# A change to a kernel

A Trainium2 kernel in Tile. Each change is traced through the code before it is run; then its result is given, and at the end why.

## The inputs

From the reference program:

~~~python
D_MODEL = 1024
BATCH = 1
SEQ = 512
DEPTH = 2
CHUNK = 64
Q_BLOCK = 128
N_MEM = 256
N_A_LAYERS = DEPTH // 2
N_B_LAYERS = DEPTH - N_A_LAYERS
EPS = 1e-6
M_HEADS = 4
M_HEAD_DIM = D_MODEL // M_HEADS
M_WIDTH = M_HEADS * M_HEAD_DIM
CONV_W = 4
B_HEADS = 8
QK_NOPE = 128
QK_ROPE = 64
QK_HEAD = QK_NOPE + QK_ROPE
V_HEAD = 128
B_WIDTH = B_HEADS * V_HEAD
Q_LORA = 384
KV_LORA = 256
ROPE_THETA = 10000.0
MEM_HEADS = 4
MEM_HEAD_DIM = 128
MEM_WIDTH = MEM_HEADS * MEM_HEAD_DIM
A_IN = 2 * M_WIDTH + 3 * M_WIDTH + 2 * M_HEADS + 2 * MEM_WIDTH
B_IN = Q_LORA + B_WIDTH + 2 * MEM_WIDTH
A_MIX = M_WIDTH + MEM_WIDTH
B_MIX = B_WIDTH + MEM_WIDTH
kernel_name = "yoco_mlstm_mla_memory_trunk"
~~~

The reference program's inputs, by name, type and shape:

~~~text
x: float32 [1, 512, 1024]
mem: float32 [1, 256, 1024]
positions: int32 [1, 512]
a_norm: float32 [1, 1024]
a_w_in: float32 [1, 1024, 6152]
a_conv_w: float32 [1, 4, 2048]
a_conv_b: float32 [1, 2048]
a_ig_bias: float32 [1, 4]
a_fg_bias: float32 [1, 4]
a_h_norm: float32 [1, 1024]
a_w_out: float32 [1, 1536, 1024]
b_norm: float32 [1, 1024]
b_w_in: float32 [1, 1024, 2432]
b_q_lat_norm: float32 [1, 384]
b_w_q_up: float32 [1, 384, 1536]
b_q_gain: float32 [1, 192]
b_w_out: float32 [1, 1536, 1024]
kv_norm: float32 [1024]
w_kv_a: float32 [1024, 320]
kv_lat_norm: float32 [256]
w_kv_b: float32 [256, 2048]
k_gain: float32 [192]
mem_norm: float32 [1024]
mem_w_kv: float32 [2, 1024, 1024]
mem_q_gain: float32 [2, 128]
mem_k_gain: float32 [2, 128]
~~~

## The kernel

This version passes the check below. Parts that the changes do not touch are left out, as marked.

~~~python
from contextlib import ExitStack
import concourse.bass as bass
import concourse.tile as tile
from concourse import mybir
from concourse._compat import with_exitstack
from concourse.masks import make_identity
F32 = mybir.dt.float32
F32R = mybir.dt.float32r
I32 = mybir.dt.int32
BF16 = mybir.dt.bfloat16
AF = mybir.ActivationFunctionType
ALU = mybir.AluOpType
AX = mybir.AxisListType
P = 128
S = 512
NT = 4
D = 1024
KT = 8
NM = 256
EPS = 1e-6
_PV = {}
_n = 0
for _name, _w in (("an", 8), ("bn", 8), ("kvn", 8), ("mn", 8), ("cw", 64), ("cb", 16), ("hn", 8),
                  ("qlg", 3), ("kvlg", 2), ("mqg", 2), ("mkg", 2), ("qgn", 1), ("kgn", 1), ("gb", 1),
                  ("qgr", 64), ("kgr", 64), ("inv", 32)):
    _PV[_name] = _n
    _n += _w
NPV = _n
NS2 = 7
ROUND = 1.5 * 2.0 ** 23
TURN = (5.112087819725275e-08, 3.2437010161333668e-12, -2.4743378162384033e-05, -1.0299422801979132e-09)
TWO_PI = (6.283203125, -1.7881393432617188e-05, 6.357301909411278e-08)
PI = 3.1415925
def weave(main, side, n=1):
    for _ in main:
        for _ in range(n):
            next(side, None)
    for _ in side:
        pass
def chain(*gens):
    for g in gens:
        yield from g
def drain(g):
    for _ in g:
        pass
@with_exitstack
def trunk(ctx: ExitStack, tc: tile.TileContext, pv_d, pos_d, x_d, memT_d, wmem_d, wg_d, wa_d, woa_d,
          wkva_d, wql_d, wb_d, wkvb_d, wqup_d, wob_d, out_d):
    nc = tc.nc
    V, A, G, PE = nc.vector, nc.scalar, nc.gpsimd, nc.tensor
    cp = ctx.enter_context(tc.tile_pool(name="cp", bufs=1))
    wp = ctx.enter_context(tc.tile_pool(name="wp", bufs=1))
    sp = ctx.enter_context(tc.tile_pool(name="sp", bufs=1))
    dp = ctx.enter_context(tc.tile_pool(name="dp", bufs=1, space=bass.MemoryType.DRAM))
    pp = ctx.enter_context(tc.tile_pool(name="pp", bufs=1, space=bass.MemoryType.PSUM))
    cnt = [0]
    def nm(s):
        cnt[0] += 1
        return f"{s}_{cnt[0]}"
    def st(shape, tag, bufs=1, dt=F32):
        return sp.tile(shape, dt, tag=tag, bufs=bufs, name=nm(tag))
    def tiny(shape, dt=F32):
        return sp.tile(shape, dt, tag="tiny", bufs=40, name=nm("tiny"))
    def s2(shape=(P, 512)):
        return st(list(shape), "s2", NS2)
    def acc(shape=(P, 512)):
        return pp.tile(list(shape), F32, tag="acc", bufs=4, name=nm("acc"))
    def att(shape=(P, 512)):
        return pp.tile(list(shape), F32, tag="att", bufs=2, name=nm("att"))
    def tps(shape=(P, 512)):
        return pp.tile(list(shape), F32, tag="tp", bufs=2, name=nm("tp"))
    pv = cp.tile([P, NPV], F32, name="pv")
    pos = cp.tile([P, NT], I32, name="pos")
    ident = cp.tile([P, P], F32, name="ident")
    mhalf = cp.tile([P, 16], F32, name="mhalf")
    one = cp.tile([P, 1], F32, name="one")
# ... lines 77 to 79 left out
    warm = cp.tile([P, 1], F32, name="warm")
    A.activation(warm, one, AF.Exp)
    def col(name, i=0):
        o = _PV[name] + i
        return pv[:, o:o + 1]
    def split(hi, lo, src, scale=None):
        if scale is None:
            A.activation(hi, src, AF.Copy)
            V.tensor_tensor(out=lo, in0=src, in1=hi.bitcast(F32), op=ALU.subtract)
        else:
            A.activation(hi, src, AF.Identity, scale=scale)
            V.scalar_tensor_tensor(out=lo, in0=src, scalar=scale, in1=hi.bitcast(F32),
                                   op0=ALU.mult, op1=ALU.subtract)
    def load(src, nk, ncol, gain=None, pieces=1):
        n = nk * ncol
        raw = wp.tile([P, 1024], F32, tag="wr", bufs=2, name=nm("wr"))
        hi = wp.tile([P, 1024], F32R, tag="wh", bufs=2, name=nm("wh"))
        lo = wp.tile([P, 1024], F32R, tag="wl", bufs=2, name=nm("wl"))
        nc.sync.dma_start(raw[:, :n], src)
        r3 = raw[:, :n].rearrange("p (k c) -> p k c", k=nk)
        if gain is not None:
            G.tensor_tensor(out=r3, in0=r3, in1=gain.unsqueeze(2).broadcast_to([P, nk, ncol]), op=ALU.mult)
        for i in range(pieces):
            ps_ = slice(i * n // pieces, (i + 1) * n // pieces)
            split(hi[:, ps_], lo[:, ps_], raw[:, ps_])
        return (hi[:, :n].rearrange("p (k c) -> p k c", k=nk), lo[:, :n].rearrange("p (k c) -> p k c", k=nk))
    def prod(items, start, stop):
        left = {}
        for it in items:
            left[id(it[0])] = left.get(id(it[0]), 0) + 1
        seen = set()
        for ps, a_, w_, lhs in items:
            for x in a_:
                PE.matmul(ps, x if lhs else w_[0], w_[0] if lhs else x,
                          start=start and id(ps) not in seen, stop=False)
                seen.add(id(ps))
        for ps, a_, w_, lhs in items:
            left[id(ps)] -= 1
            PE.matmul(ps, a_[0] if lhs else w_[1], w_[1] if lhs else a_[0], start=False,
                      stop=stop and left[id(ps)] == 0)
    def prod_tok(pss, act, w, nk, k0, first, last, done=None):
        n = len(pss)
        step = 1 if last else 2
        for t0 in range(0, n, step):
# ... lines 124 to 127 left out
            if step == 2 or t0 % 2 == 1:
                yield
    def sub(pair, *idx):
        return (pair[0][idx], pair[1][idx])
    def rpow(out, ss, mul, add, n):
        t = tiny([P, n])
        G.tensor_scalar(t, ss, mul, add, op0=ALU.mult, op1=ALU.add)
        G.tensor_tensor(out=out, in0=t, in1=mhalf[:, :n], op=ALU.pow)
    def sqsum(src, accum, scale=1.0):
        j = st([P, 512], "junk", 1, BF16)
        A.activation(j[:, :src.shape[-1]], src, AF.Square, scale=scale, accum_out=accum)
    def proj_T(w, hT, ps):
        for k in range(0, KT, 4):
            prod([(ps, sub(hT, slice(None), j), sub(w, slice(None), j), False) for j in range(k, k + 4)],
                 k == 0, k == 4)
            yield
    def rows(hT, k, t):
        return sub(hT, slice(None), k, slice(t * P, (t + 1) * P))
    def silu2(out, src, t=None):
        t = s2() if t is None else t
        A.activation(t, src, AF.Tanh, scale=0.5)
        V.scalar_tensor_tensor(out=out, in0=t, scalar=1.0, in1=src, op0=ALU.add, op1=ALU.mult)
    rs_mem = cp.tile([P, 2], F32, name="rs_mem")
    gg = cp.tile([P, 3], F32, name="gg")
# ... lines 152 to 170 left out
        def tok(k, t):
            i = (slice(None), k % 4, slice(t * P, (t + 1) * P))
            return his[k // 4][i], los[k // 4][i]
# ... lines 174 to 182 left out
    def mem_kv(l, mT, mkT, mv, preload=None):
        for half in range(2):
# ... lines 185 to 188 left out
            if half == 0:
# ... lines 190 to 199 left out
                for t in range(2):
                    for h in range(4):
                        hs = slice(h * P, (h + 1) * P)
                        V.tensor_scalar(mks[t][:, hs], mks[t][:, hs], r[:, t, h:h + 1], None, op0=ALU.mult)
            else:
                for t in range(2):
                    A.activation(mv[:, t], pss[t], AF.Identity, scale=rs_mem[:, t:t + 1])
                for t in range(2):
                    tp = tps([P, 4, P])
                    for h in range(4):
                        PE.transpose(tp[:, h], mks[t][:, h * P:(h + 1) * P], ident)
                    A.activation(mkT[:, :, t * P:(t + 1) * P], tp, AF.Identity, scale=gg[:, l:l + 1])
    def mem_proj(w_d, hT, gain, tag, mu):
        mq = [st([P, 2, S], tag[0], tag[1]) for _ in range(4)]
        sz = mq[1::2]
        mq = mq[0::2]
        rq = st([P, NT, 4], "rq", 1)
        ss = tiny([P, NT, 4])
        mu.extend((mq, sz, rq))
        pss = [acc() for _ in range(NT)]
        for c in range(4):
            w = load(w_d[c], 2, 512, None if gain is None else pv[:, _PV[gain] + 2 * c:_PV[gain] + 2 * c + 2])
            yield from prod_tok(pss, lambda k, t: rows(hT, k, t), w, 2, 2 * c, c == 0, c == 3)
        qs = []
        for t in range(NT):
            q = s2()
            qs.append(q)
            A.activation(q, pss[t], AF.Copy)
            for h in range(4):
                sqsum(q[:, h * P:(h + 1) * P], ss[:, t, h:h + 1])
        rpow(rq.rearrange("p a b -> p (a b)"), ss.rearrange("p a b -> p (a b)"), 1.0, P * EPS, 16)
        for c in range(4):
            w = load(w_d[4 + c], KT, P, None if gain is None else pv[:, _PV[gain]:_PV[gain] + KT])
            ps = acc()
            yield from proj_T(w, hT, ps)
            silu2(sz[c // 2][:, c % 2], ps)
            tp = tps([P, 4, P])
            for h in range(4):
                PE.transpose(tp[:, h], qs[c][:, h * P:(h + 1) * P], ident)
            for j in range(2):
                V.tensor_copy(mq[j][:, :, c * P:(c + 1) * P], tp[:, 2 * j:2 * j + 2])
            yield
    def softmax_rows(ps, n, rq, ncol):
        mx = tiny([P, n])
        V.tensor_reduce(mx, ps, axis=AX.X, op=ALU.max)
        nb = tiny([P, n])
        V.scalar_tensor_tensor(out=nb, in0=mx, scalar=-1.0, in1=rq, op0=ALU.mult, op1=ALU.mult)
        pr = s2([P, 512])
        p3 = pr[:, :n * ncol].rearrange("p (a b) -> p a b", a=n)
        sm = tiny([P, n])
        for j in range(n):
            A.activation(p3[:, j], ps[:, j], AF.Exp, bias=nb[:, j:j + 1], scale=rq[:, j:j + 1],
                         accum_out=sm[:, j:j + 1])
        V.reciprocal(sm, sm)
        for j in range(n):
            V.tensor_scalar(p3[:, j], p3[:, j], sm[:, j:j + 1], None, op0=ALU.mult)
        return p3
    def gate_out(yT, row, ps, sz):
        y = s2()
        V.scalar_tensor_tensor(out=y, in0=ps, scalar=0.5, in1=sz, op0=ALU.mult, op1=ALU.mult)
        split(yT[0][:, row], yT[1][:, row], y)
    def mem_attn(mu, mkT, mv, yT):
        mq, sz, rq = mu
        prs, pTs = {}, {}
        def scores(h):
            prs[h] = []
            for j in range(2):
                ps = att([P, 2, 256])
                for t in range(2):
                    tt = 2 * j + t
                    PE.matmul(ps[:, t], mq[h // 2][:, h % 2, tt * P:(tt + 1) * P], mkT[:, h], start=True, stop=True)
                prs[h].append(softmax_rows(ps, 2, rq[:, 2 * j:2 * j + 2, h], 256))
        def trans(h):
            pT = st([P, 2, S], "s4", 2)
            for kt in range(2):
                tp = tps()
                for t in range(NT):
                    PE.transpose(tp[:, t * P:(t + 1) * P], prs[h][t // 2][:, t % 2, kt * P:(kt + 1) * P], ident)
                if kt == 0:
                    A.activation(pT[:, kt], tp, AF.Copy)
                else:
                    V.tensor_copy(pT[:, kt], tp)
            pTs[h] = pT
        def values(h):
            ps = att()
            for kt in range(2):
                PE.matmul(ps, mv[:, kt, h * P:(h + 1) * P], pTs[h][:, kt], start=kt == 0, stop=kt == 1)
            gate_out(yT, 8 + h, ps, sz[h // 2][:, h % 2])
        for i in range(6):
            if 0 <= i - 1 < 4:
                trans(i - 1)
            if i < 4:
                scores(i)
            if 0 <= i - 2 < 4:
                values(i - 2)
            yield
    def load_x(src, eng):
        xs = []
        for half in range(2):
            ts = []
            for j in range(2):
                t_ = st([P, 2, 512], "u4", 5)
                eng.dma_start(t_, src[j * 256:(j + 1) * 256, half * 512:(half + 1) * 512]
                              .rearrange("(t p) c -> p t c", p=P))
                ts += [t_[:, 0], t_[:, 1]]
            xs.append(ts)
        return xs
    def out_proj(w_d, yT, done):
        for half in range(2):
            pss = [acc() for _ in range(NT)]
            for c in range(6):
                w = load(w_d[half * 6 + c], 2, 512)
                yield from prod_tok(pss, lambda k, t: rows(yT, (8, 9, 10, 11, 0, 1, 2, 3, 4, 5, 6, 7)[k], t), w, 2, 2 * c,
                                    c == 0, c == 5, lambda t, ps: done(half, t, ps))
    A.dma_start(pv, pv_d)
    A.dma_start(pos, pos_d)
    tabs = cp.tile([P, 4, NT, 64], F32, name="tabs")
    def rope_tables():
# ... lines 318 to 325 left out
        def rnd(out, src, mag=1.0):
            V.tensor_scalar(out, src, ROUND * mag, ROUND * mag, op0=ALU.add, op1=ALU.subtract)
        def tt(out, x, y, op):
            V.tensor_tensor(out=out, in0=x, in1=y, op=op)
        def fma(out, x, c, y):
            V.scalar_tensor_tensor(out=out, in0=x, scalar=c, in1=y, op0=ALU.mult, op1=ALU.add)
# ... lines 332 to 335 left out
        V.tensor_scalar(t1, a0, TURN[0], None, op0=ALU.mult)
# ... lines 337 to 339 left out
        V.tensor_scalar(t1, a1, TURN[2], None, op0=ALU.mult)
# ... lines 341 to 346 left out
        def reduce():
            V.tensor_scalar(t1, r, 0.15915494309189535, None, op0=ALU.mult)
            rnd(t1, t1)
            for c in TWO_PI:
                fma(r, t1, -c, r)
# ... lines 352 to 360 left out
        cs = t2.rearrange("p (a b) -> p a b", a=NT)
        for i, gname in enumerate(("qgr", "kgr")):
            o = _PV[gname]
            g1 = pv[:, o:o + 32].unsqueeze(1).broadcast_to([P, NT, 32])
            g2 = pv[:, o + 32:o + 64].unsqueeze(1).broadcast_to([P, NT, 32])
            tt(tabs[:, 2 * i, :, 0:32], cs, g1, ALU.mult)
            tt(tabs[:, 2 * i, :, 32:64], cs, g2, ALU.mult)
            V.tensor_scalar(a1, t1, -1.0, None, op0=ALU.mult)
            tt(tabs[:, 2 * i + 1, :, 0:32], a1.rearrange("p (a b) -> p a b", a=NT), g2, ALU.mult)
            tt(tabs[:, 2 * i + 1, :, 32:64], sn, g1, ALU.mult)
    def new_mkv():
        return st([P, 4, NM], "mkT"), st([P, 2, 512], "mv")
    V.tensor_tensor(out=gg[:, 0:2], in0=pv[:, _PV["mqg"]:_PV["mqg"] + 2],
                    in1=pv[:, _PV["mkg"]:_PV["mkg"] + 2], op=ALU.mult)
    V.tensor_tensor(out=gg[:, 2:3], in0=col("qgn"), in1=col("kgn"), op=ALU.mult)
    pre = {}
    def early(q):
        if q < 2:
            pre[q] = load(wmem_d[0, q], 2, 512, pieces=2)
    mT, mnorm = load_memT(True, early)
    mkT, mv = new_mkv()
    hT = (st([P, KT, S], "hTh", 1, F32R), st([P, KT, S], "hTl", 1, F32R))
    yT = (st([P, 12, S], "yTh", 1, F32R), st([P, 12, S], "yTl", 1, F32R))
    def x_prep(xs, hT):
        rs = tiny([P, NT])
        sa = tiny([P, 2, NT])
        for half in range(2):
            for t in range(NT):
                if t % 2:
                    j = st([P, 512], "junk", 1, BF16)
                    V.scalar_tensor_tensor(out=j, in0=xs[half][t], scalar=1.0, in1=xs[half][t], op0=ALU.mult,
                                           op1=ALU.mult, accum_out=sa[:, half, t:t + 1])
                else:
                    sqsum(xs[half][t], sa[:, half, t:t + 1])
        V.tensor_tensor(out=sa[:, 0], in0=sa[:, 0], in1=sa[:, 1], op=ALU.add)
        rpow(rs, sa[:, 0], 1.0 / D, EPS, NT)
        for half in range(2):
# ... lines 398 to 410 left out
    for _ in range(3):
        next(kv0)
    mnorm()
    next(xp)
    weave(kv0, xp)
    bcol = cp.tile([P, NT, 4, 4], F32, name="bcol")
    em = cp.tile([P, NT, 4], F32, name="em")
    m4 = st([P, S], "m4")
    def gates():
        w = load(wg_d, KT, 36)
        ps = acc([36, S])
        prod([(ps, sub(hT, slice(None), k), sub(w, slice(None), k), False) for k in range(KT)], True, True)
        gw = st([36, 2, S], "s4", 2)
        fr = gw[32:36, 0]
        e = gw[32:36, 1]
        A.activation(fr, ps[32:36], AF.Identity, bias=pv[32:36, _PV["gb"]:_PV["gb"] + 1])
        A.activation(e, fr, AF.Abs)
        A.activation(e, e, AF.Exp, scale=-1.0)
        A.activation(e, e, AF.Ln, bias=one[32:36])
        lf = s2([4, S])
        V.scalar_tensor_tensor(out=lf, in0=fr, scalar=0.0, in1=e, op0=ALU.min, op1=ALU.subtract)
# ... lines 432 to 437 left out
        V.tensor_tensor_scan(b, mask, lf, 0.0, op0=ALU.mult, op1=ALU.add)
        R = s2([P, S])
        V.memset(R, 0.0)
        V.tensor_tensor(out=R[0:4], in0=ir, in1=b, op=ALU.subtract)
        b3 = b.rearrange("p (a b) -> p a b", a=NT)
        T = tiny([4, 3, 4])
        V.tensor_copy(T[:, 0], b3[:, :, P - 1])
        V.tensor_tensor(out=T[:, 1, 0:3], in0=T[:, 0, 0:3], in1=T[:, 0, 1:4], op=ALU.add)
        V.tensor_tensor(out=T[:, 2, 0:2], in0=T[:, 1, 0:2], in1=T[:, 0, 2:4], op=ALU.add)
# ... lines 447 to 456 left out
        V.scalar_tensor_tensor(out=lf, in0=b, scalar=-1.0, in1=ir, op0=ALU.mult, op1=ALU.subtract)
        V.tensor_scalar(lf, lf, 85.0, None, op0=ALU.min)
        tp = tps([P, NT, P])
# ... lines 460 to 463 left out
        tp = tps([P, NT, 4])
# ... lines 465 to 469 left out
    def a_qk(h):
        i0 = 8 + 20 * (h // 2) + 12 * (h % 2)
        for name in "qk":
            heads[h][name] = st([P, 2, S], "qk", 4)
        for i in range(4):
            w = load(wa_d[i0 + i], KT, P)
            ps = acc()
            yield from proj_T(w, hT, ps)
            j = (8 if i >= 2 else 0) + 2 * h + i % 2
            raw = s2()
            A.activation(raw, ps, AF.Copy)
            u = s2()
            V.tensor_scalar(u, raw, col("cw", 48 + j), col("cb", j), op0=ALU.mult, op1=ALU.add)
            for d in range(1, 4):
                V.scalar_tensor_tensor(out=u[:, d:], in0=raw[:, :S - d], scalar=col("cw", (3 - d) * 16 + j),
                                       in1=u[:, d:], op0=ALU.mult, op1=ALU.add)
            silu2(heads[h]["qk"[i // 2]][:, i % 2], u, raw)
            yield
    def tok_proj(i0, evac):
        pss = [acc() for _ in range(NT)]
        for c in range(4):
            w = load(wa_d[i0 + c], 2, 512)
            yield from prod_tok(pss, lambda k, t: rows(hT, k, t), w, 2, 2 * c, c == 0, c == 3, evac)
    def a_v(pr):
        vs = []
        for j in range(2):
            v = st([P, NT, 258], "v", 2)
            G.memset(v[:, :, 256:258], 1.0)
            heads[2 * pr + j]["v"] = v
            vs.append(v)
        def evac(t, ps):
            for j in range(2):
                A.activation(vs[j][:, t, 0:256], ps[:, j * 256:(j + 1) * 256], AF.Copy)
        return tok_proj(12 + 20 * pr, evac)
    def a_oz(h):
        gt = st([P, NT, 256], ("gt", "z4")[h % 2])
        heads[h]["g"] = gt
        def evac(t, ps):
            th = s2()
            A.activation(th, ps, AF.Tanh, scale=0.5)
            V.scalar_tensor_tensor(out=th[:, 256:], in0=th[:, 256:], scalar=1.0, in1=ps[:, 256:],
                                   op0=ALU.add, op1=ALU.mult)
            V.scalar_tensor_tensor(out=gt[:, t], in0=th[:, :256], scalar=1.0, in1=th[:, 256:],
                                   op0=ALU.add, op1=ALU.mult)
        return tok_proj(8 + 20 * (h // 2) + (8, 16)[h % 2], evac)
    OFF = (0, 512, 896, 1152)
    def blk(c, i):
        o = OFF[c] + (i - c) * P
        return slice(o, o + P)
    def a_attn(h):
        q, k, v, gt = (heads[h][n] for n in "qkvg")
        mb = s2()
        G.partition_broadcast(mb, m4[32 * h:32 * h + 1, :])
        e = st([P, 1280], "e", 1)
        for c in range(NT):
            dg = e[:, blk(c, c)]
            G.tensor_scalar(dg, mb[:, c * P:(c + 1) * P], -1.0, bcol[:, c, 0, h:h + 1], op0=ALU.mult, op1=ALU.add)
            G.affine_select(dg, dg, pattern=[[1, P]], compare_op=ALU.is_ge, fill=-1.0e5, base=0,
                            channel_multiplier=-1)
            A.activation(dg, dg, AF.Exp)
            for i in range(c + 1, NT):
                A.activation(e[:, blk(c, i)], mb[:, i * P:(i + 1) * P], AF.Exp, bias=bcol[:, c, i - c, h:h + 1],
                             scale=-1.0)
        for c in range(NT):
            n = (NT - c) * P
            ps = att()
            for d in range(2):
                PE.matmul(ps[:, :n], k[:, d, c * P:(c + 1) * P], q[:, d, c * P:], start=d == 0, stop=d == 1)
            es = e[:, OFF[c]:OFF[c] + n]
            V.scalar_tensor_tensor(out=es, in0=ps[:, :n], scalar=1.0 / 64.0, in1=es, op0=ALU.mult, op1=ALU.mult)
            if c == 1:
                yield
        yield
        num = st([P, NT, 258], "s4", 2)
        ss = tiny([P, NT])
        for i in range(NT):
            ps = att()
            for c in range(i + 1):
                PE.matmul(ps[:, :258], e[:, blk(c, i)], v[:, c], start=c == 0, stop=c == i)
            A.activation(num[:, i], ps[:, :258], AF.Copy)
            sqsum(num[:, i, 0:256], ss[:, i:i + 1])
            if i == 1:
                yield
        den = tiny([P, NT])
        V.scalar_tensor_tensor(out=den, in0=num[:, :, 256], scalar=-1.0, in1=num[:, :, 256], op0=ALU.mult, op1=ALU.max)
        V.tensor_tensor(out=den, in0=den, in1=em[:, :, h], op=ALU.max)
        V.reciprocal(den, den)
        V.tensor_tensor(out=ss, in0=ss, in1=den, op=ALU.mult)
        V.tensor_tensor(out=ss, in0=ss, in1=den, op=ALU.mult)
        r = tiny([P, NT])
        rpow(r, ss, 1.0 / 256, EPS, NT)
        V.scalar_tensor_tensor(out=r, in0=den, scalar=0.25, in1=r, op0=ALU.mult, op1=ALU.mult)
        for i in range(NT):
            V.scalar_tensor_tensor(out=num[:, i, 0:256], in0=num[:, i, 0:256], scalar=r[:, i:i + 1], in1=gt[:, i],
                                   op0=ALU.mult, op1=ALU.mult)
        yield
        yield
        for d in range(2):
            tp = tps()
            for i in range(NT):
                PE.transpose(tp[:, i * P:(i + 1) * P], num[:, i, d * P:(d + 1) * P], ident)
            row = 2 * h + d
            split(yT[0][:, row], yT[1][:, row], tp, col("hn", row))
        yield
    mu = []
    drain(mem_proj(wa_d, hT, None, ("u4", 5), mu))
    weave(chain(a_qk(0), a_v(0), a_oz(0)), mem_attn(mu, mkT, mv, yT))
    rope_tables()
    weave(chain(a_qk(1), a_oz(1)), a_attn(0))
    weave(chain(a_qk(2), a_v(1), a_oz(2)), a_attn(1))
    weave(chain(a_qk(3), a_oz(3)), a_attn(2))
    x1 = []
    x1_d = dp.tile([S, D], F32, name="x1_d")
    ss1 = cp.tile([P, NT, 2], F32, name="ss1")
    def a_done(half, t, ps):
        V.tensor_tensor(out=x1[half][t], in0=ps, in1=x1[half][t], op=ALU.add)
        sqsum(x1[half][t], ss1[:, t, half:half + 1])
        nc.sync.dma_start(x1_d[t * P:(t + 1) * P, half * 512:(half + 1) * 512], x1[half][t])
    x1.extend(load_x(x_d, nc.sync))
    op = out_proj(woa_d, yT, a_done)
    at = a_attn(3)
    for _ in range(12):
        next(op)
        next(at, None)
    drain(at)
    mT, _ = load_memT(False)
    drain(op)
    mkT, mv = new_mkv()
    kv1 = mem_kv(1, mT, mkT, mv)
    hT = (st([P, KT, S], "hTh", 1, F32R), st([P, KT, S], "hTl", 1, F32R))
    yT = (st([P, 12, S], "yTh", 1, F32R), st([P, 12, S], "yTl", 1, F32R))
    def b_prep():
        for t in range(NT):
            s1 = tiny([P, 1])
            V.tensor_tensor(out=s1, in0=ss1[:, t, 0:1], in1=ss1[:, t, 1:2], op=ALU.add)
            rs = tiny([P, 1])
            rpow(rs, s1, 1.0 / D, EPS, 1)
            for half in range(2):
                xn = s2()
                V.tensor_scalar(xn, x1[half][t], rs, None, op0=ALU.mult)
                tp = tps([P, 4, P])
                for k in range(4):
                    PE.transpose(tp[:, k], xn[:, k * P:(k + 1) * P], ident)
                split(hT[0][:, half * 4:half * 4 + 4, t * P:(t + 1) * P],
                      hT[1][:, half * 4:half * 4 + 4, t * P:(t + 1) * P], tp)
            yield
    weave(kv1, b_prep())
    sspe = cp.tile([P, NT], F32, name="sspe")
    ckT = tuple([t_[:, k] for k in range(2)] for t_ in [st([P, 2, S], "u4", 5, F32R) for _ in range(2)])
    ql = [st([P, 2, S], "u4", 5, F32R) for _ in range(3)]
    qlT = ([ql[0][:, 0], ql[0][:, 1], ql[1][:, 0]], [ql[2][:, 0], ql[2][:, 1], ql[1][:, 1]])
    class Latent:
        def __init__(self, w_d, ncol, gain, n, dstT, gname):
            self.w_d, self.ncol, self.gain, self.n, self.dstT, self.gname = w_d, ncol, gain, n, dstT, gname
        def mm(self):
            self.pss = [acc() for _ in range(NT)]
            for c in range(4):
                w = load(self.w_d[c], 2, self.ncol, pv[:, _PV[self.gain] + 2 * c:_PV[self.gain] + 2 * c + 2])
                yield from prod_tok([ps[:, :self.ncol] for ps in self.pss], lambda k, t: rows(hT, k, t), w, 2, 2 * c,
                                    c == 0, c == 3)
        def evac(self):
            ss = tiny([P, NT])
            self.cs = []
            for t in range(NT):
                c_ = s2()
                self.cs.append(c_)
                A.activation(c_[:, :self.ncol], self.pss[t][:, :self.ncol], AF.Copy)
                sqsum(c_[:, :self.n], ss[:, t:t + 1])
                if self.ncol > self.n:
                    sqsum(c_[:, self.n:self.ncol], sspe[:, t:t + 1])
            r = tiny([P, NT])
            rpow(r, ss, 1.0 / self.n, EPS, NT)
            for t in range(NT):
                c_ = self.cs[t][:, :self.n]
                V.tensor_scalar(c_, c_, r[:, t:t + 1], None, op0=ALU.mult)
        def trans(self):
            for k in range(self.n // P):
                tp = tps()
                for t in range(NT):
                    PE.transpose(tp[:, t * P:(t + 1) * P], self.cs[t][:, k * P:(k + 1) * P], ident)
                split(self.dstT[0][k], self.dstT[1][k], tp, col(self.gname, k))
    lk = Latent(wkva_d, 320, "kvn", 256, ckT, "kvlg")
    lq = Latent(wql_d, 384, "bn", 384, qlT, "qlg")
    def rope(out, src, ti, tmp, tab):
        G.tensor_tensor(out=out, in0=src, in1=tab(2 * ti, 0, 64), op=ALU.mult)
        G.tensor_tensor(out=tmp[..., 0:32], in0=src[..., 32:64], in1=tab(2 * ti + 1, 0, 32), op=ALU.mult)
        G.tensor_tensor(out=tmp[..., 32:64], in0=src[..., 0:32], in1=tab(2 * ti + 1, 32, 64), op=ALU.mult)
        G.tensor_tensor(out=out, in0=out, in1=tmp, op=ALU.add)
    kb = st([P, NT, 64], "m4")
    drain(lk.mm())
    lk.evac()
    for t in range(NT):
        rope(kb[:, t], lk.cs[t][:, 256:320], 1, st([P, 64], "qt", 2), lambda i, a, b, t=t: tabs[:, i, t, a:b])
    drain(lq.mm())
    lk.trans()
    lq.evac()
    mu = []
    mp = mem_proj(wb_d, hT, "bn", ("qk", 4), mu)
    for _ in range(4):
        next(mp)
    lq.trans()
    drain(mp)
    pairs = {}
    def lat(c, k, t):
        return c[0][k][:, t * P:(t + 1) * P], c[1][k][:, t * P:(t + 1) * P]
    def b_z(p, c):
        sz = pairs[p]["z"]
        w = load(wb_d[8 + 2 * p + c], KT, P, pv[:, _PV["bn"]:_PV["bn"] + KT])
        ps = acc()
        yield from proj_T(w, hT, ps)
        silu2(sz[:, c], ps)
        yield
    def b_kv(p):
        d = pairs.setdefault(p, {})
        kns = st([P, NT, 256], "s4", 2)
        krs = s2([P, NT, P])
        d["v"] = vt = st([P, NT, 256], ("gt", "mkT")[p % 2])
        d["rr"] = st([P, 2, S], "v", 2)
        d["z"] = st([P, 2, S], ("z4", "mv")[p % 2])
        d["ks"] = kns, krs
        w = load(wkvb_d[p], 2, 512)
        for t in range(NT):
            ps = acc()
            prod([(ps, lat(ckT, k, t), sub(w, slice(None), k), True) for k in range(2)], True, True)
            V.tensor_copy(kns[:, t], ps[:, 0:256])
            A.activation(vt[:, t], ps[:, 256:512], AF.Copy)
            ss = tiny([P, 2])
            for h in range(2):
                sqsum(kns[:, t, h * P:(h + 1) * P], ss[:, h:h + 1])
            V.tensor_scalar(ss, ss, sspe[:, t:t + 1], None, op0=ALU.add)
            r2 = tiny([P, 2])
            rpow(r2, ss, 1.0 / 192, EPS, 2)
            for h in range(2):
                hs = slice(h * P, (h + 1) * P)
                V.tensor_scalar(kns[:, t, hs], kns[:, t, hs], r2[:, h:h + 1], None, op0=ALU.mult)
                G.tensor_scalar(krs[:, t, h * 64:(h + 1) * 64], kb[:, t], r2[:, h:h + 1], None, op0=ALU.mult)
            yield
    def b_kvT(p):
        d = pairs[p]
        kns, krs = d["ks"]
        d["kn"] = kn = st([P, 2, S], "qk", 4)
        for h in range(2):
            tp = tps()
            for t in range(NT):
                PE.transpose(tp[:, t * P:(t + 1) * P], kns[:, t, h * P:(h + 1) * P], ident)
            A.activation(kn[:, h], tp, AF.Identity, scale=gg[:, 2:3])
        tp = tps()
        for t in range(NT):
            PE.transpose(tp[:, t * P:(t + 1) * P], krs[:, t], ident)
        V.tensor_copy(d["rr"][:, 0], tp)
    def b_q(p):
        d = pairs[p]
        d["rq"] = rqp = st([P, NT, 2], "rqp", 2)
        w = load(wqup_d[p][:, 0:768], 2, 384), load(wqup_d[p][:, 768:1152], 1, 384)
        qns = st([P, NT, 256], "s4", 2)
        qrs = s2([P, NT, P])
        d["qs"] = qns, qrs
        ssq = tiny([P, NT, 2])
        for t in range(NT):
            ps = acc([P, 384])
            prod([(ps, lat(qlT, k, t), sub(w[k // 2], slice(None), k % 2), True) for k in range(3)], True, True)
            p3 = ps.rearrange("p (a b) -> p a b", a=2)
            V.tensor_copy(qns[:, t].rearrange("p (a b) -> p a b", a=2), p3[:, :, 0:P])
            qx = st([P, 2, 64], "qx", 2)
            A.activation(qx, p3[:, :, P:192], AF.Copy)
            for h in range(2):
                sqsum(p3[:, h], ssq[:, t, h:h + 1])
            rope(qrs[:, t].rearrange("p (a b) -> p a b", a=2), qx, 0, st([P, 2, 64], "qt", 2),
                 lambda i, a, b, t=t: tabs[:, i, t, a:b].unsqueeze(1).broadcast_to([P, 2, b - a]))
            yield
        rpow(rqp.rearrange("p a b -> p (a b)"), ssq.rearrange("p a b -> p (a b)"), 1.0, 192 * EPS, 8)
    def b_qT(p):
        d = pairs[p]
        qns, qrs = d["qs"]
        d["qn"] = qn = st([P, 2, S], "qk", 4)
        for h in range(2):
            tp = tps()
            for t in range(NT):
                PE.transpose(tp[:, t * P:(t + 1) * P], qns[:, t, h * P:(h + 1) * P], ident)
            V.tensor_copy(qn[:, h], tp)
        tp = tps()
        for t in range(NT):
            PE.transpose(tp[:, t * P:(t + 1) * P], qrs[:, t], ident)
        V.tensor_copy(d["rr"][:, 1], tp)
    def b_attn(p):
        kn, qn, rr, vt, sz, rqp = (pairs[p][n] for n in ("kn", "qn", "rr", "v", "z", "rq"))
        prs, pTs = {}, {}
        def scores(h, i):
            hr = slice(h * 64, (h + 1) * 64)
            n = (i + 1) * P
            qs = slice(i * P, (i + 1) * P)
            ps = att()
            PE.matmul(ps[:, :n], qn[:, h, qs], kn[:, h, :n], start=True, stop=False)
            PE.matmul(ps[:, :n], rr[hr, 1, qs], rr[hr, 0, :n], start=False, stop=True)
            V.memset(ps[0:64, n - 64:n], -1.0e30)
            prs[h, i] = softmax_rows(ps[:, :n].rearrange("p (a b) -> p a b", a=1), 1, rqp[:, i, h:h + 1], n)
        def trans(h, i):
            if i == 0:
                pTs[h] = st([P, 1280], "e", 1)
            tp = tps([P, NT, P])
            for c in range(i + 1):
                PE.transpose(tp[:, c], prs[h, i][:, 0, c * P:(c + 1) * P], ident)
            o = i * (i + 1) // 2
            dst = pTs[h].rearrange("p (a b) -> p a b", b=P)[:, o:o + i + 1]
            if i % 2:
                A.activation(dst, tp[:, :i + 1], AF.Copy)
            else:
                V.tensor_copy(dst, tp[:, :i + 1])
        def values(h):
            ps = att()
            for i in range(NT):
                for c in range(i + 1):
                    o = (i * (i + 1) // 2 + c) * P
                    PE.matmul(ps[:, i * P:(i + 1) * P], vt[:, c, h * P:(h + 1) * P], pTs[h][:, o:o + P],
                              start=c == 0, stop=c == i)
            gate_out(yT, 2 * p + h, ps, sz[:, h])
        units = [(h, i) for h in range(2) for i in (3, 2, 1, 0)]
        units = [(h, i) for h in range(2) for i in range(NT)]
        lag = 2
        for n in range(len(units) + lag + 1):
            if n < len(units):
                scores(*units[n])
            if 0 <= n - lag < len(units):
                trans(*units[n - lag])
            m = n - lag - 1
            if m >= 0 and m % 4 == 3:
                values(m // 4)
            yield
    def b_pair(p):
        yield from b_kv(p)
        z = b_z(p, 0)
        yield next(z)
        b_kvT(p)
        yield from z
        yield from b_q(p)
        z = b_z(p, 1)
        yield next(z)
        b_qT(p)
        yield from z
    weave(b_pair(0), mem_attn(mu, mkT, mv, yT))
    for p in range(1, 4):
        weave(b_pair(p), b_attn(p - 1))
    x1 = load_x(x1_d, nc.sync)
    def b_done(half, t, ps):
        o = s2()
        V.tensor_tensor(out=o, in0=ps, in1=x1[half][t], op=ALU.add)
        A.dma_start(out_d[t * P:(t + 1) * P, half * 512:(half + 1) * 512], o)
    weave(out_proj(wob_d, yT, b_done), b_attn(3), 2)
_OUTS = [((1, S, D), 'float32')]
def _pack(i):
    import numpy as np
    def c(a):
        return np.ascontiguousarray(a)
    def cols(v):
        v = np.asarray(v, dtype=np.float32).reshape(-1, P)
        return v.T
    def chunk(w, k0, nk, c0, nc_):
        b = w[k0 * P:(k0 + nk) * P, c0:c0 + nc_].reshape(nk, P, nc_)
        return b.transpose(1, 0, 2).reshape(P, nk * nc_)
# ... lines 829 to 834 left out
    def rep(v):
        return np.broadcast_to(v, (P, v.shape[0]))
# ... lines 837 to 845 left out
    r["x"] = c(f["x"][0])
    r["memT"] = c(f["mem"][0].T.reshape(KT, P, NM).transpose(1, 0, 2))
    r["wmem"] = c(np.stack([np.stack([chunk(f["mem_w_kv"][l], 2 * k, 2, half * 512, 512)
                                      for half in range(2) for k in range(4)]) for l in range(2)]))
    wa = f["a_w_in"][0]
    gp = np.zeros((D, 36), np.float32)
    gp[:, 0:4] = wa[:, 5120:5124]
    gp[:, 32:36] = wa[:, 5124:5128]
    r["wg"] = c(chunk(gp, 0, KT, 0, 36))
    ch = [chunk(wa, 2 * k, 2, 5128, 512) for k in range(4)]
    ch += [chunk(wa, 0, KT, 5640 + t * P, P) for t in range(4)]
    def qk(h):
        return [chunk(wa, 0, KT, base + h * 256 + t * P, P) for base in (0, 1024) for t in range(2)]
    def oz(h):
        w = np.concatenate([wa[:, 3072 + h * 256:3328 + h * 256], wa[:, 4096 + h * 256:4352 + h * 256]], axis=1)
        return [chunk(w, 2 * k, 2, 0, 512) for k in range(4)]
    for pr in range(2):
# ... lines 863 to 866 left out
    def wout(w):
        return c(np.stack([chunk(w, (8, 10, 0, 2, 4, 6)[cc], 2, half * 512, 512)
                           for half in range(2) for cc in range(6)]))
# ... lines 870 to 884 left out
def kernel(**inputs):
# ... lines 886 to 893 left out
    for name in ("pv", "pos", "x", "memT", "wmem", "wg", "wa", "woa", "wkva", "wql", "wb", "wkvb", "wqup",
# ... lines 895 to 897 left out
        args.append(nc.dram_tensor(f"in_{name}_dram", a.shape, _mybir.dt.from_np(a.dtype), kind="ExternalInput").ap())
    args.append(nc.dram_tensor("out_0_dram", (S, D), _mybir.dt.from_np(_np.dtype("float32")),
# ... lines 900 to 905 left out
~~~

## The check

Each version is built for the chip and then run in the instruction-level simulator with its race detector on. The run must end, and the outputs must be finite and agree with the reference within bounds. A version can fail by a data race, a semaphore race, a deadlock, NaN or inf, wrong values, a read of memory that it has not written, or a refusal by the build. The simulator fills memory that was never written with NaN and refuses most reads of bytes that still belong to an earlier tile. Tile gives a tile its slot at its first write; tiles of one tag take their slots in the order in which the code first writes them, while other ready work may be reordered; a deadlock over slots is found when the kernel is built. The race detector takes semaphore waits and drains, with what follows from them, as order. Queue order serves between TensorE's matmuls and transposes, except in the row-tile case below; on another engine it does not order a compute instruction's write after an earlier compute instruction's read, whatever the distance. It also counts as data races, when nothing orders them, two engines on one PSUM bank and 32-partition quadrant, reads included; two matmuls from different row tiles of one tiling mode into one bank and quadrant; and two Pool instructions in which different Q7 cores both read or both write the same 16 partitions, the cores being counted from each operand's start partition. A wait on an engine's compute instruction covers its earlier compute instructions. Most reads of SBUF or PSUM bytes last written under another tensor's name are refused, padding included.

## Change 1, to the kernel above

~~~diff
--- before.py
+++ after.py
@@ -26,7 +26,7 @@
     _PV[_name] = _n
     _n += _w
 NPV = _n
-NS2 = 7
+NS2 = 6
 ROUND = 1.5 * 2.0 ** 23
 TURN = (5.112087819725275e-08, 3.2437010161333668e-12, -2.4743378162384033e-05, -1.0299422801979132e-09)
 TWO_PI = (6.283203125, -1.7881393432617188e-05, 6.357301909411278e-08)
@@ -203,16 +203,16 @@
                         V.tensor_scalar(mks[t][:, hs], mks[t][:, hs], r[:, t, h:h + 1], None, op0=ALU.mult)
             else:
                 for t in range(2):
-                    A.activation(mv[:, t], pss[t], AF.Identity, scale=rs_mem[:, t:t + 1])
+                    split(mv[0][:, t], mv[1][:, t], pss[t], rs_mem[:, t:t + 1])
                 for t in range(2):
                     tp = tps([P, 4, P])
                     for h in range(4):
                         PE.transpose(tp[:, h], mks[t][:, h * P:(h + 1) * P], ident)
-                    A.activation(mkT[:, :, t * P:(t + 1) * P], tp, AF.Identity, scale=gg[:, l:l + 1])
+                    ts_ = slice(t * P, (t + 1) * P)
+                    split(mkT[0][:, :, ts_], mkT[1][:, :, ts_], tp, gg[:, l:l + 1])
     def mem_proj(w_d, hT, gain, tag, mu):
-        mq = [st([P, 2, S], tag[0], tag[1]) for _ in range(4)]
-        sz = mq[1::2]
-        mq = mq[0::2]
+        mq = [(st([P, 2, S], *tag[0], F32R), st([P, 2, S], *tag[1], F32R)) for _ in range(2)]
+        sz = [st([P, 2, S], *tag[0]) for _ in range(2)]
         rq = st([P, NT, 4], "rq", 1)
         ss = tiny([P, NT, 4])
         mu.extend((mq, sz, rq))
@@ -237,7 +237,7 @@
             for h in range(4):
                 PE.transpose(tp[:, h], qs[c][:, h * P:(h + 1) * P], ident)
             for j in range(2):
-                V.tensor_copy(mq[j][:, :, c * P:(c + 1) * P], tp[:, 2 * j:2 * j + 2])
+                split(mq[j][0][:, :, c * P:(c + 1) * P], mq[j][1][:, :, c * P:(c + 1) * P], tp[:, 2 * j:2 * j + 2])
             yield
     def softmax_rows(ps, n, rq, ncol):
         mx = tiny([P, n])
@@ -267,23 +267,21 @@
                 ps = att([P, 2, 256])
                 for t in range(2):
                     tt = 2 * j + t
-                    PE.matmul(ps[:, t], mq[h // 2][:, h % 2, tt * P:(tt + 1) * P], mkT[:, h], start=True, stop=True)
+                    prod([(ps[:, t], sub(mq[h // 2], slice(None), h % 2, slice(tt * P, (tt + 1) * P)),
+                           sub(mkT, slice(None), h), True)], True, True)
                 prs[h].append(softmax_rows(ps, 2, rq[:, 2 * j:2 * j + 2, h], 256))
         def trans(h):
-            pT = st([P, 2, S], "s4", 2)
+            pT = st([P, 2, S], "s4", 2, F32R), st([P, 2, S], ("gt", "z4")[h % 2], 1, F32R)
             for kt in range(2):
                 tp = tps()
                 for t in range(NT):
                     PE.transpose(tp[:, t * P:(t + 1) * P], prs[h][t // 2][:, t % 2, kt * P:(kt + 1) * P], ident)
-                if kt == 0:
-                    A.activation(pT[:, kt], tp, AF.Copy)
-                else:
-                    V.tensor_copy(pT[:, kt], tp)
+                split(pT[0][:, kt], pT[1][:, kt], tp)
             pTs[h] = pT
         def values(h):
             ps = att()
-            for kt in range(2):
-                PE.matmul(ps, mv[:, kt, h * P:(h + 1) * P], pTs[h][:, kt], start=kt == 0, stop=kt == 1)
+            prod([(ps, sub(pTs[h], slice(None), kt), sub(mv, slice(None), kt, slice(h * P, (h + 1) * P)), False)
+                  for kt in range(2)], True, True)
             gate_out(yT, 8 + h, ps, sz[h // 2][:, h % 2])
         for i in range(6):
             if 0 <= i - 1 < 4:
@@ -369,7 +367,8 @@
             tt(tabs[:, 2 * i + 1, :, 0:32], a1.rearrange("p (a b) -> p a b", a=NT), g2, ALU.mult)
             tt(tabs[:, 2 * i + 1, :, 32:64], sn, g1, ALU.mult)
     def new_mkv():
-        return st([P, 4, NM], "mkT"), st([P, 2, 512], "mv")
+        return ((st([P, 4, NM], "mkT", 1, F32R), st([P, 4, NM], "v", 2, F32R)),
+                (st([P, 2, 512], "mv", 1, F32R), st([P, 2, 512], "v", 2, F32R)))
     V.tensor_tensor(out=gg[:, 0:2], in0=pv[:, _PV["mqg"]:_PV["mqg"] + 2],
                     in1=pv[:, _PV["mkg"]:_PV["mkg"] + 2], op=ALU.mult)
     V.tensor_tensor(out=gg[:, 2:3], in0=col("qgn"), in1=col("kgn"), op=ALU.mult)
@@ -417,9 +416,17 @@
     em = cp.tile([P, NT, 4], F32, name="em")
     m4 = st([P, S], "m4")
     def gates():
-        w = load(wg_d, KT, 36)
-        ps = acc([36, S])
-        prod([(ps, sub(hT, slice(None), k), sub(w, slice(None), k), False) for k in range(KT)], True, True)
+        w = load(wg_d, KT, 8)
+        pg = acc([P, NT, 8])
+        gtk = st([P, NT, 36], "qk", 4)
+        G.memset(gtk, 0.0)
+        for t in range(NT):
+            prod([(pg[:, t], rows(hT, k, t), sub(w, slice(None), k), True) for k in range(KT)], True, True)
+        V.tensor_copy(gtk[:, :, 0:4], pg[:, :, 0:4])
+        V.tensor_copy(gtk[:, :, 32:36], pg[:, :, 4:8])
+        ps = tps([36, S])
+        for t in range(NT):
+            PE.transpose(ps[:, t * P:(t + 1) * P], gtk[:, t], ident)
         gw = st([36, 2, S], "s4", 2)
         fr = gw[32:36, 0]
         e = gw[32:36, 1]
@@ -493,13 +500,13 @@
     def a_v(pr):
         vs = []
         for j in range(2):
-            v = st([P, NT, 258], "v", 2)
-            G.memset(v[:, :, 256:258], 1.0)
+            v = st([P, NT, 258], "v", 2, F32R), st([P, NT, 256], "u4", 5, F32R)
+            G.memset(v[0][:, :, 256:258].bitcast(F32), 1.0)
             heads[2 * pr + j]["v"] = v
             vs.append(v)
         def evac(t, ps):
             for j in range(2):
-                A.activation(vs[j][:, t, 0:256], ps[:, j * 256:(j + 1) * 256], AF.Copy)
+                split(vs[j][0][:, t, 0:256], vs[j][1][:, t], ps[:, j * 256:(j + 1) * 256])
         return tok_proj(12 + 20 * pr, evac)
     def a_oz(h):
         gt = st([P, NT, 256], ("gt", "z4")[h % 2])
@@ -520,23 +527,28 @@
         q, k, v, gt = (heads[h][n] for n in "qkvg")
         mb = s2()
         G.partition_broadcast(mb, m4[32 * h:32 * h + 1, :])
-        e = st([P, 1280], "e", 1)
-        for c in range(NT):
-            dg = e[:, blk(c, c)]
-            G.tensor_scalar(dg, mb[:, c * P:(c + 1) * P], -1.0, bcol[:, c, 0, h:h + 1], op0=ALU.mult, op1=ALU.add)
-            G.affine_select(dg, dg, pattern=[[1, P]], compare_op=ALU.is_ge, fill=-1.0e5, base=0,
-                            channel_multiplier=-1)
-            A.activation(dg, dg, AF.Exp)
-            for i in range(c + 1, NT):
-                A.activation(e[:, blk(c, i)], mb[:, i * P:(i + 1) * P], AF.Exp, bias=bcol[:, c, i - c, h:h + 1],
-                             scale=-1.0)
+        ph = st([P, 1280], "e", 1, F32R)
+        pl = st([P, 896], "u4", 5, F32R), st([P, 384], "u4", 5, F32R)
+        def low(c, i):
+            o = blk(c, i).start - (0 if c < 2 else 896)
+            return pl[c // 2][:, o:o + P]
         for c in range(NT):
             n = (NT - c) * P
+            e = s2()
+            G.tensor_scalar(e[:, :P], mb[:, c * P:(c + 1) * P], -1.0, bcol[:, c, 0, h:h + 1], op0=ALU.mult, op1=ALU.add)
+            G.affine_select(e[:, :P], e[:, :P], pattern=[[1, P]], compare_op=ALU.is_ge, fill=-1.0e5, base=0,
+                            channel_multiplier=-1)
+            A.activation(e[:, :P], e[:, :P], AF.Exp)
+            for i in range(c + 1, NT):
+                A.activation(e[:, (i - c) * P:(i - c + 1) * P], mb[:, i * P:(i + 1) * P], AF.Exp,
+                             bias=bcol[:, c, i - c, h:h + 1], scale=-1.0)
             ps = att()
             for d in range(2):
                 PE.matmul(ps[:, :n], k[:, d, c * P:(c + 1) * P], q[:, d, c * P:], start=d == 0, stop=d == 1)
-            es = e[:, OFF[c]:OFF[c] + n]
-            V.scalar_tensor_tensor(out=es, in0=ps[:, :n], scalar=1.0 / 64.0, in1=es, op0=ALU.mult, op1=ALU.mult)
+            V.scalar_tensor_tensor(out=e[:, :n], in0=ps[:, :n], scalar=1.0 / 64.0, in1=e[:, :n], op0=ALU.mult,
+                                   op1=ALU.mult)
+            o = OFF[c] - (0 if c < 2 else 896)
+            split(ph[:, OFF[c]:OFF[c] + n], pl[c // 2][:, o:o + n], e[:, :n])
             if c == 1:
                 yield
         yield
@@ -545,7 +557,9 @@
         for i in range(NT):
             ps = att()
             for c in range(i + 1):
-                PE.matmul(ps[:, :258], e[:, blk(c, i)], v[:, c], start=c == 0, stop=c == i)
+                PE.matmul(ps[:, :258], ph[:, blk(c, i)], v[0][:, c], start=c == 0, stop=False)
+                PE.matmul(ps[:, :258], low(c, i), v[0][:, c], start=False, stop=False)
+                PE.matmul(ps[:, :256], ph[:, blk(c, i)], v[1][:, c], start=False, stop=c == i)
             A.activation(num[:, i], ps[:, :258], AF.Copy)
             sqsum(num[:, i, 0:256], ss[:, i:i + 1])
             if i == 1:
@@ -572,7 +586,7 @@
             split(yT[0][:, row], yT[1][:, row], tp, col("hn", row))
         yield
     mu = []
-    drain(mem_proj(wa_d, hT, None, ("u4", 5), mu))
+    drain(mem_proj(wa_d, hT, None, (("u4", 5), ("qk", 4)), mu))
     weave(chain(a_qk(0), a_v(0), a_oz(0)), mem_attn(mu, mkT, mv, yT))
     rope_tables()
     weave(chain(a_qk(1), a_oz(1)), a_attn(0))
@@ -615,9 +629,12 @@
             yield
     weave(kv1, b_prep())
     sspe = cp.tile([P, NT], F32, name="sspe")
-    ckT = tuple([t_[:, k] for k in range(2)] for t_ in [st([P, 2, S], "u4", 5, F32R) for _ in range(2)])
-    ql = [st([P, 2, S], "u4", 5, F32R) for _ in range(3)]
-    qlT = ([ql[0][:, 0], ql[0][:, 1], ql[1][:, 0]], [ql[2][:, 0], ql[2][:, 1], ql[1][:, 1]])
+    ckT, qlT = [], []
+    def new_lat(n):
+        ts = [st([P, 2, S], "u4", 5, F32R) for _ in range(n)]
+        if n == 2:
+            return [[t_[:, k] for k in range(2)] for t_ in ts]
+        return [[ts[0][:, 0], ts[0][:, 1], ts[1][:, 0]], [ts[2][:, 0], ts[2][:, 1], ts[1][:, 1]]]
     class Latent:
         def __init__(self, w_d, ncol, gain, n, dstT, gname):
             self.w_d, self.ncol, self.gain, self.n, self.dstT, self.gname = w_d, ncol, gain, n, dstT, gname
@@ -643,6 +660,7 @@
                 c_ = self.cs[t][:, :self.n]
                 V.tensor_scalar(c_, c_, r[:, t:t + 1], None, op0=ALU.mult)
         def trans(self):
+            self.dstT.extend(new_lat(self.n // P))
             for k in range(self.n // P):
                 tp = tps()
                 for t in range(NT):
@@ -656,19 +674,22 @@
         G.tensor_tensor(out=tmp[..., 32:64], in0=src[..., 0:32], in1=tab(2 * ti + 1, 32, 64), op=ALU.mult)
         G.tensor_tensor(out=out, in0=out, in1=tmp, op=ALU.add)
     kb = st([P, NT, 64], "m4")
-    drain(lk.mm())
-    lk.evac()
-    for t in range(NT):
-        rope(kb[:, t], lk.cs[t][:, 256:320], 1, st([P, 64], "qt", 2), lambda i, a, b, t=t: tabs[:, i, t, a:b])
-    drain(lq.mm())
-    lk.trans()
-    lq.evac()
+    kl = cp.tile([P, 2, S], F32R, name="kl")
+    G.memset(kl[64:128, 0].bitcast(F32), 0.0)
+    G.memset(kl[0:64, 1].bitcast(F32), 0.0)
+    def latents():
+        yield from lk.mm()
+        lk.evac()
+        for t in range(NT):
+            rope(kb[:, t], lk.cs[t][:, 256:320], 1, st([P, 64], "qt", 2), lambda i, a, b, t=t: tabs[:, i, t, a:b])
+        yield from lq.mm()
+        lk.trans()
+        lq.evac()
+        yield
+        lq.trans()
     mu = []
-    mp = mem_proj(wb_d, hT, "bn", ("qk", 4), mu)
-    for _ in range(4):
-        next(mp)
-    lq.trans()
-    drain(mp)
+    drain(mem_proj(wb_d, hT, "bn", (("qk", 4), ("u4", 5)), mu))
+    weave(latents(), mem_attn(mu, mkT, mv, yT))
     pairs = {}
     def lat(c, k, t):
         return c[0][k][:, t * P:(t + 1) * P], c[1][k][:, t * P:(t + 1) * P]
@@ -684,7 +705,6 @@
         kns = st([P, NT, 256], "s4", 2)
         krs = s2([P, NT, P])
         d["v"] = vt = st([P, NT, 256], ("gt", "mkT")[p % 2])
-        d["rr"] = st([P, 2, S], "v", 2)
         d["z"] = st([P, 2, S], ("z4", "mv")[p % 2])
         d["ks"] = kns, krs
         w = load(wkvb_d[p], 2, 512)
@@ -707,16 +727,21 @@
     def b_kvT(p):
         d = pairs[p]
         kns, krs = d["ks"]
-        d["kn"] = kn = st([P, 2, S], "qk", 4)
+        d["kn"] = kn = st([P, 2, S], "qk", 4, F32R), st([P, 2, S], "qk", 4, F32R)
+        d["kh"] = kh = st([P, 2, S], "v", 2, F32R)
         for h in range(2):
             tp = tps()
             for t in range(NT):
                 PE.transpose(tp[:, t * P:(t + 1) * P], kns[:, t, h * P:(h + 1) * P], ident)
-            A.activation(kn[:, h], tp, AF.Identity, scale=gg[:, 2:3])
+            split(kn[0][:, h], kn[1][:, h], tp, gg[:, 2:3])
         tp = tps()
         for t in range(NT):
             PE.transpose(tp[:, t * P:(t + 1) * P], krs[:, t], ident)
-        V.tensor_copy(d["rr"][:, 0], tp)
+        for h in range(2):
+            hs = slice(h * 64, (h + 1) * 64)
+            A.activation(kh[hs, h], tp[hs], AF.Copy)
+            V.tensor_copy(kh[64 - h * 64:128 - h * 64, h], tp[hs])
+            V.tensor_tensor(out=kl[hs, h], in0=tp[hs], in1=kh[hs, h].bitcast(F32), op=ALU.subtract)
     def b_q(p):
         d = pairs[p]
         d["rq"] = rqp = st([P, NT, 2], "rqp", 2)
@@ -741,26 +766,32 @@
     def b_qT(p):
         d = pairs[p]
         qns, qrs = d["qs"]
-        d["qn"] = qn = st([P, 2, S], "qk", 4)
+        d["qn"] = qn = st([P, 2, S], "qk", 4, F32R), st([P, 2, S], "qk", 4, F32R)
+        d["qr"] = qr = st([P, 2, S], "v", 2, F32R)
         for h in range(2):
             tp = tps()
             for t in range(NT):
                 PE.transpose(tp[:, t * P:(t + 1) * P], qns[:, t, h * P:(h + 1) * P], ident)
-            V.tensor_copy(qn[:, h], tp)
+            split(qn[0][:, h], qn[1][:, h], tp)
         tp = tps()
         for t in range(NT):
             PE.transpose(tp[:, t * P:(t + 1) * P], qrs[:, t], ident)
-        V.tensor_copy(d["rr"][:, 1], tp)
+        for h in range(2):
+            hs = slice(h * 64, (h + 1) * 64)
+            A.activation(qr[hs, h], tp[hs], AF.Copy)
+            V.tensor_tensor(out=qr[64 - h * 64:128 - h * 64, h], in0=tp[hs], in1=qr[hs, h].bitcast(F32),
+                            op=ALU.subtract)
     def b_attn(p):
-        kn, qn, rr, vt, sz, rqp = (pairs[p][n] for n in ("kn", "qn", "rr", "v", "z", "rq"))
+        kn, qn, kh, qr, vt, sz, rqp = (pairs[p][n] for n in ("kn", "qn", "kh", "qr", "v", "z", "rq"))
         prs, pTs = {}, {}
         def scores(h, i):
-            hr = slice(h * 64, (h + 1) * 64)
             n = (i + 1) * P
+            m = max(n, 256)
             qs = slice(i * P, (i + 1) * P)
             ps = att()
-            PE.matmul(ps[:, :n], qn[:, h, qs], kn[:, h, :n], start=True, stop=False)
-            PE.matmul(ps[:, :n], rr[hr, 1, qs], rr[hr, 0, :n], start=False, stop=True)
+            prod([(ps[:, :m], sub(qn, slice(None), h, qs), sub(kn, slice(None), h, slice(0, m)), True)], True, False)
+            PE.matmul(ps[:, :m], qr[:, h, qs], kh[:, h, :m], start=False, stop=False)
+            PE.matmul(ps[:, :m], qr[:, h, qs], kl[:, h, :m], start=False, stop=True)
             V.memset(ps[0:64, n - 64:n], -1.0e30)
             prs[h, i] = softmax_rows(ps[:, :n].rearrange("p (a b) -> p a b", a=1), 1, rqp[:, i, h:h + 1], n)
         def trans(h, i):
@@ -797,16 +828,14 @@
             yield
     def b_pair(p):
         yield from b_kv(p)
-        z = b_z(p, 0)
-        yield next(z)
-        b_kvT(p)
-        yield from z
+        yield from b_z(p, 0)
         yield from b_q(p)
         z = b_z(p, 1)
         yield next(z)
+        b_kvT(p)
         b_qT(p)
         yield from z
-    weave(b_pair(0), mem_attn(mu, mkT, mv, yT))
+    drain(b_pair(0))
     for p in range(1, 4):
         weave(b_pair(p), b_attn(p - 1))
     x1 = load_x(x1_d, nc.sync)
@@ -848,10 +877,7 @@
     r["wmem"] = c(np.stack([np.stack([chunk(f["mem_w_kv"][l], 2 * k, 2, half * 512, 512)
                                       for half in range(2) for k in range(4)]) for l in range(2)]))
     wa = f["a_w_in"][0]
-    gp = np.zeros((D, 36), np.float32)
-    gp[:, 0:4] = wa[:, 5120:5124]
-    gp[:, 32:36] = wa[:, 5124:5128]
-    r["wg"] = c(chunk(gp, 0, KT, 0, 36))
+    r["wg"] = c(chunk(wa, 0, KT, 5120, 8))
     ch = [chunk(wa, 2 * k, 2, 5128, 512) for k in range(4)]
     ch += [chunk(wa, 0, KT, 5640 + t * P, P) for t in range(4)]
     def qk(h):
~~~

### Trace

1. Inventory, in diff order.
- `NS2` 7 to 6: one "s2" slot fewer.
- `mem_kv`, `new_mkv`: mkT and mv become hi/lo F32R pairs, the lows in tag "v" (2 slots).
- `mem_proj`: mq becomes F32R pairs; tags now come as two (tag, bufs) pairs, "u4" (5) and "qk" (4).
- `mem_attn`: products through `prod`; the low of pT in "gt" or "z4".
- `gates`: weight 8 columns wide, `pg` in an acc bank, `gtk` in "qk", transposed into tp.
- `a_v`: v low `[P, NT, 256]` in "u4".
- `a_attn`: e per c in "s2", ph in "e", pl as two tiles in "u4".
- Latents: tiles obtained inside `trans`; `latents()` woven with `mem_attn`.
- `kl` in cp; `kh` and `qr` in "v"; kn and qn as pairs in "qk"; `scores` widened to m.
- `b_pair` reordered; `wg` packing without padding.

2. Space. "s2" loses 2048 B per partition; `kl` adds 2*512*4 = 4096 B. The tagged tiles fit existing slot sizes: pl is 896*4 = 3584 B in a 4096 B "u4" slot, ph is 5120 B in "e". Growth is about 2 KiB.

3. Are the new "v" uses safe in layer A? mkT low and mv low hold both slots until `mem_attn` ends. `a_qk(0)` yields 4*(2+1) = 12 times and `mem_attn` 6 times, so all its reads are traced before `a_v(0)` first writes "v". The slots can be freed without `a_v`. The line `weave(chain(a_qk(0), a_v(0), a_oz(0)), mem_attn(...))` closes it.

4. "u4" through the first half. `load_x` for x takes 4, released by `x_prep`. `mem_proj` takes 2 mq highs and 2 sz: 4 of 5, last read in `mem_attn`. `a_v(0)` takes 2 lows after that. `a_attn(0)` adds two pl: 2 + 2 = 4. With `a_attn(1)`, woven with `a_qk(2)` first, everything of heads 0 and 1 is traced before `a_v(1)`. Then heads 2 and 3 hold 2 lows, and `a_attn(2)` adds two pl: 4 of 5. No stall to this point.

5. `low(c, i)`: for c=0, offsets 0 to 511; c=1, 512 to 895; c=2, 896-896 = 0; c=3, 1152-896 = 256, ending at 384. All lie inside pl[0] (896) and pl[1] (384). The split writes the same ranges. Indices agree.

6. Values in `a_attn`: does `stop` on only `ps[:, :256]` matter? Columns 256:258 get start at c=0 and then adds. The Trainium skill's PSUM page states that the last flag acts as no flag on hardware, so the sums stand; whether a builder check wants a stop there is not shown.

7. `gates`: `prod([(pg[:, t], rows(hT, k, t), ...) for k in range(KT)], True, True)`. `prod` keys on `id(ps)`: `start=start and id(ps) not in seen`. The comprehension evaluates `pg[:, t]` once for each k, and the list keeps all eight alive. Are these eight objects? If indexing builds a fresh view, the ids differ, so every k has start=True on its first matmul. By the same PSUM page a start clears the bits and overwrites: k=1 discards k=0, and so on, until only k=7's high terms remain plus the low-weight terms of all eight. On a chip the gates would then come from about 128 of 1024 rows: finite and wrong. In the old code `ps` was a single object shared by all items. The scores in `mem_attn` and `b_attn` pass one item each, and `values` passes one `ps`, so they are free of this.

8. Now the end of layer A, for "u4". The unchanged lines come in this order: `x1.extend(load_x(x_d, nc.sync))`, `op = out_proj(...)`, `at = a_attn(3)`, then `next(op)` and `next(at, None)`. `load_x` does `t_ = st([P, 2, 512], "u4", 5)` over 2 halves by 2 j: 4 tiles, first written by its DMAs. The DMAs read only `x_d`, so nothing stops them once slots are free.

9. First writes of "u4" in code order: v low of head 2, v low of head 3, pl of `a_attn(2)` (2), x1 (4), pl of `a_attn(3)` (2). After `a_attn(2)`, head 2's low and its pl go free. Head 3's low remains: it is read by `PE.matmul(ps[:, :256], ph[:, blk(c, i)], v[1][:, c], ...)` in `a_attn(3)`. So 1 + 4 = 5 slots are taken when pl[0] of `a_attn(3)` first needs one, at the split for c=0.

10. Can any of the five be released first? Head 3's low waits for ph and the values stage of `a_attn(3)`. The stage i=0 alone needs `low(0, 0)`, hence pl[0], and the values of i=3 need a block of every c. An x1 tile is last read in `b_prep`, `V.tensor_scalar(xn, x1[half][t], rs, ...)`, and before it is updated by `a_done` with the finished out_proj sum. `out_proj` takes rows `(8, 9, 10, 11, 0, ..., 6, 7)`; at c=5 it reads yT rows 6 and 7. Those are written by `a_attn(3)`: `row = 2 * h + d` with h=3.

11. The cycle: pl of head 3 waits for an x1 or v-low slot; x1 waits for `b_prep`, which waits for `a_done`, for yT rows 6 and 7, for num, for pl; the v low waits for the values stage, for pl. Could reordering put pl ahead of x1? Tiles of one tag are first written in code order, and x1 comes before `a_attn(3)`. In the old kernel e and v held no "u4" slot, so x1's four fitted.

12. Later places, briefly. `kl`: rows 64:128 of h=0 and 0:64 of h=1 are zeroed, and `kl[hs, h]` fills the rest, so it is fully written. `qr` holds q high in hs and q low in the other half; with `kh` duplicated in both halves and `kl` zero opposite, the three terms come out. For i=0, m=256 reads `kn` columns to 256, written in `b_kvT`. The writes shifted by 64 partitions take one SBUF input each at most, beside PSUM. Slot use in `rope_tables` and `gates` under six "s2" is partly left out and not judged.

13. Weighing. The fault of step 7 would show only in a run. The slot cycle of steps 8 to 11 holds on every schedule and is met while the kernel is built, so it comes first. The forecast is a deadlock over the "u4" slots at `a_attn(3)`.

Verdict before the run: it deadlocks (chance of passing: 3 in 100).

### Result

The version deadlocked.

~~~text
DeadlockException: Deadlock detected!
Tile u4_564_3201 (needed by I-3217, InstTensorTensor from kernel.py::88) is waiting for a slot of tag 'u4' of pool 'sp' (bufs=5); all of that tag's slots are held by u4_386_2146, u4_551_3168, u4_552_3170, u4_553_3172, u4_554_3174.
Tile att_583_3318 (needed by I-3319, InstMatmult from kernel.py::560) is waiting for a slot of tag 'att' of pool 'pp' (bufs=2); all of that tag's slots are held by att_579_3289, att_581_3296.
Tile wh_624_3575 (needed by I-3578, InstActivation from kernel.py::87) is waiting for a slot of tag 'wh' of pool 'wp' (bufs=2); all of that tag's slots are held by wh_602_3467, wh_621_3545.
Tile acc_616_3540 (needed by I-3550, InstMatmult from kernel.py::113) is waiting for a slot of tag 'acc' of pool 'pp' (bufs=4); all of that tag's slots are held by acc_555_3176, acc_556_3177, acc_557_3178, acc_558_3179.
Tile wr_629_3634 (needed by I-3637, InstDMACopy from kernel.py::98) is waiting for a slot of tag 'wr' of pool 'wp' (bufs=2); all of that tag's slots are held by wr_623_3574, wr_626_3604.
If the tiles on a line above must be live at the same time, raise bufs= for their tag or give some of them another tag.
  line 927, in kernel: with _tile.TileContext(nc, schedule_with_timeline_sim=True) as tc:
~~~

## Trying a fix

Steps 8 to 11 found it. `u4_564_3201` is head 3's `pl[0]`; `u4_386_2146` is head 3's value low, and `u4_551_3168` to `u4_554_3174` are x1. The "qk" tag serves here: `q` and `k` of head 3 leave two of its four slots.

~~~diff
--- before.py
+++ after.py
@@ -422,5 +422,6 @@
         G.memset(gtk, 0.0)
         for t in range(NT):
-            prod([(pg[:, t], rows(hT, k, t), sub(w, slice(None), k), True) for k in range(KT)], True, True)
+            pgt = pg[:, t]
+            prod([(pgt, rows(hT, k, t), sub(w, slice(None), k), True) for k in range(KT)], True, True)
         V.tensor_copy(gtk[:, :, 0:4], pg[:, :, 0:4])
         V.tensor_copy(gtk[:, :, 32:36], pg[:, :, 4:8])
@@ -529,5 +530,6 @@
         G.partition_broadcast(mb, m4[32 * h:32 * h + 1, :])
         ph = st([P, 1280], "e", 1, F32R)
-        pl = st([P, 896], "u4", 5, F32R), st([P, 384], "u4", 5, F32R)
+        ptag = ("qk", 4) if h == 3 else ("u4", 5)
+        pl = st([P, 896], *ptag, F32R), st([P, 384], *ptag, F32R)
         def low(c, i):
             o = blk(c, i).start - (0 if c < 2 else 896)
@@ -676,6 +678,5 @@
     kb = st([P, NT, 64], "m4")
     kl = cp.tile([P, 2, S], F32R, name="kl")
-    G.memset(kl[64:128, 0].bitcast(F32), 0.0)
-    G.memset(kl[0:64, 1].bitcast(F32), 0.0)
+    V.memset(kl[:, 0:2].bitcast(F32), 0.0)
     def latents():
         yield from lk.mm()
~~~

x1 and one value low fill "u4"; head 3's `q`, `k` and two `pl` fill "qk". Two hidden faults are mended, though the second was perhaps no fault: one `pgt` gives `prod` one identity, hence one start per group, and `V.memset` replaces a Pool write of partitions 64 to 127 by cores counted from 64. Left-out tags, the 4096 B of `kl` and float32r operands zeroed or filled through a bitcast remain risks, so success is likelier than not. Chance of passing: 66 in 100.

The patched version passed the check.

The run confirms that two "qk" slots suffice for head 3's `pl`; it was not run on a chip. The patch cures the fault for the check and keeps the change. Head 3's `pl` now waits for "qk" slots instead. Moving `load_x` behind head 3's first `pl` writes, but before `a_done` is traced, might also do. "Two hidden faults are mended" is unproven: no run showed either, and none tested the `pgt` or `V.memset` edit alone.

## Why change 1 failed

The deciding rule comes from the check: tiles of one tag are first written in code order, so x1 takes its "u4" slots before head 3's `pl`, and a held slot is freed only after its tile's last use. Before change 1, `e` used tag "e" and v used tag "v", so x1's four tiles fitted in the five "u4" slots.

On a chip. The build stops while the instructions are being ordered, so no program exists and nothing reaches a chip.

The trace in hindsight. The forecast was right. Steps 8 to 11 decided it.

Step 3 is false in "all its reads are traced before `a_v(0)` first writes "v"": `a_v` is a plain function, so its `G.memset` is traced while the arguments of `chain(...)` are evaluated, before `mem_attn`. Step 4 is false likewise in "everything of heads 0 and 1 is traced before `a_v(1)`": its memsets precede `a_attn(1)`. Its "u4" counts stand, because the lows are first written in `evac`.

Step 7, the gates, was tested by no run on its own and rests on whether each `pg[:, t]` is a new object. The patched version leaves the question open: its `prod` gets one shared `pgt` for each group.

To carry over. When tiles move to a tag that a later prefetch also fills, list the tag's first writes in code order and count the slots held at each. Then check whether the prefetched tiles can be released without the tiles written after them.
